# A change to a kernel

A Trainium2 kernel in raw Bass. Each change is traced through the code before it is run; then its result is given, and at the end why.

## The inputs

From the reference program:

~~~python
D_MODEL = 1024
BATCH = 1
SEQ = 512
DEPTH = 1
DEC_BATCH = 8
DEC_SEQ = 4
PAST_LEN = 2048
PAGE_SIZE = 128
HEAD_DIM = 64
N_MLSTM_HEADS = 8
N_NSA_HEADS = 8
N_KV_HEADS = 2
GQ = N_NSA_HEADS // N_KV_HEADS
MLSTM_W = N_MLSTM_HEADS * HEAD_DIM
NSA_W = N_NSA_HEADS * HEAD_DIM
MIX_WIDTH = MLSTM_W + NSA_W
KV_W = N_KV_HEADS * HEAD_DIM
MLSTM_CHUNK = 64
MLSTM_CONV = 4
CMP_BLOCK = 32
SEL_BLOCK = 64
SEL_TOPK = 16
WINDOW = 512
NSA_QBLOCK = 64
N_BUCKETS = 32
MAX_DISTANCE = 128
D_FF = 2688
FFN_CONV = 3
ALPHA = (2.0 * DEPTH) ** 0.25
BETA = (8.0 * DEPTH) ** -0.25
LN_EPS = 1e-5
IN_SIZES = (2 * MLSTM_W, MLSTM_W, MLSTM_W, N_MLSTM_HEADS, N_MLSTM_HEADS,
            NSA_W, KV_W, KV_W, KV_W, KV_W, KV_W, KV_W, 3 * N_NSA_HEADS)
IN_WIDTH = sum(IN_SIZES)
kernel_name = "hymba_mlstm_nsa_convffn_decode_step"
~~~

The reference program's inputs, by name, type and shape:

~~~text
x_prompt: float32 [1, 512, 1024]
x_sample: float32 [8, 4, 1024]
cache_nsa_kv: float32 [160, 128, 4, 2, 64]
cache_win_kv: float32 [8, 512, 2, 2, 64]
state_mlstm_c: float32 [8, 8, 64, 64]
state_mlstm_n: float32 [8, 8, 64]
state_mlstm_m: float32 [8, 8]
state_mlstm_conv: float32 [8, 3, 1024]
state_ffn_conv: float32 [8, 2, 5376]
page_table: int32 [8, 16]
w_in: float32 [1024, 3368]
b_in: float32 [3368]
mlstm_conv_w: float32 [4, 1024]
mlstm_conv_b: float32 [1024]
mlstm_norm_w: float32 [512]
nsa_pool_w: float32 [2, 32, 2]
rel_bias: float32 [32, 8]
w_out: float32 [1024, 1024]
ln1_w: float32 [1024]
ln1_b: float32 [1024]
w_up: float32 [1024, 5376]
b_up: float32 [5376]
ffn_conv_w: float32 [3, 5376]
ffn_conv_b: float32 [5376]
w_down: float32 [2688, 1024]
b_down: float32 [1024]
ln2_w: float32 [1024]
ln2_b: float32 [1024]
~~~

## The kernel

This version passes the check below. Parts that the changes do not touch are left out, as marked.

~~~python
import math
from contextlib import ExitStack
import numpy as np
import concourse.bass as bass
from concourse import mybir
F32 = mybir.dt.float32
F32R = mybir.dt.float32r
I32 = mybir.dt.int32
ALU = mybir.AluOpType
ACT = mybir.ActivationFunctionType
AX = mybir.AxisListType.X
D = 1024
KD = D // 128
T = 512
QT = T // 128
NB, TS = 8, 4
# ... lines 17 to 19 left out
NT = T + NS
HALF = T // 2
H, HD = 8, 64
# ... lines 23 to 36 left out
PAIRS, LAG = QT * 2 * GQ, 2
# ... lines 38 to 49 left out
Z_MQ, Z_MK, Z_MO, Z_MV = 11, 15, 19, 23
# ... lines 51 to 57 left out
COL, NCOL = table(("b_in", ZT), ("mconv_w", 32), ("mconv_b", 8), ("norm_w", 4), ("ln1_w", 8), ("ln1_b", 8),
                  ("b_up", UP), ("fconv_w", 3 * UP), ("fconv_b", UP), ("b_down", 8), ("ln2_w", 8), ("ln2_b", 8))
C128, NC128 = table(("ident", 128), ("causal", 128), ("avg", 128), ("ones", 128), ("hblk", 8), ("onehot", 580),
# ... lines 61 to 68 left out
def constants():
    f = np.float32
    p = np.arange(128)
    c = {"ident": np.eye(128), "causal": np.where(p[None, :] >= p[:, None], 0, NEG), "avg": np.full((128, 128), 1 / D),
# ... lines 73 to 146 left out
TURN = {b: n for n, b in enumerate(b for half in decode_halves() for b in score_sets_of(*half) + bundles_of(*half))}
BUNDLE = {b: n for n, b in enumerate(b for half in decode_halves() for b in bundles_of(*half))}
# ... lines 149 to 159 left out
def layer(nc, a):
    with ExitStack() as ctx:
# ... lines 162 to 165 left out
        def large(suffix, dt):
            return [(name + suffix, shape, dt) for name, shape in (
# ... lines 168 to 171 left out
                ("mixt", [128, KD, NT]),
# ... lines 173 to 176 left out
        xt, zt, wring, whi_f, mixt, arena = (sb(*t) for t in large("", F32))
# ... lines 178 to 196 left out
        var = sb("var", [128, 32])
        epsc = sb("epsc", [128, 1])
# ... lines 199 to 205 left out
        bank = [q4[i // 2][:, i % 2, :] for i in range(8)]
# ... lines 207 to 212 left out
        def vec(name, i, p0=0, p1=128):
            n = COL[name][0] + i
            return col[p0:p1, n:n + 1]
# ... lines 216 to 218 left out
        ident, causal, avg, ones = k128("ident"), k128("causal"), k128("avg"), k128("ones")
        tv = arena[:, 0:2080].rearrange("p (i h c) -> p i h c", i=QT, h=H)
        tk = arena[:, 2080:4640].rearrange("p (i c) -> p i c", i=QT + 1)
        tkv = arena[:, 4640:7200].rearrange("p (i k c) -> p i k c", i=QT + 1, k=4)
        tb = arena[:, 7200:11296].rearrange("p (h x) -> p h x", h=H)
        flat_mixt = mixt[:, :, :].rearrange("p k c -> p (k c)")
# ... lines 225 to 229 left out
        ctv = smem[:, 0:2048].rearrange("p (c n) -> p c n", c=4)
# ... lines 231 to 235 left out
        rows = mixt[0:40, 0:4, :].rearrange("p k c -> p (k c)")[:, 0:2048].rearrange("p (s c) -> p s c", s=2)
        hc = zt[:, Z_MV:Z_MV + 4, :].rearrange("p k c -> p (k c)")[:, 0:2048].rearrange("p (j h d) -> p j h d", j=4, h=H)
# ... lines 238 to 248 left out
        qm = flat_nq[:, 0:1152].rearrange("p (t b x) -> p t b x", t=4, b=NB)
# ... lines 250 to 279 left out
        s32 = flat_nq[0:32, 1152:1312]
# ... lines 281 to 306 left out
        xt_lo, mixt_lo, zt_lo = xt_r, mixt_r, zt_r
        arena_hi = wide(arena_r)
        mix_hi = [arena_r[:, n:n + 4 * NT].rearrange("p (k c) -> p k c", k=4) for n in (0, 4640)]
# ... lines 310 to 319 left out
        x_hi, x_lo, m_hi, m_lo = sem("x_hi"), sem("x_lo"), sem("m_hi"), sem("m_lo")
# ... lines 321 to 334 left out
        ml_st, ml_ce, ml_v, ml_cb, ml_n, ml_wv = (sem(n) for n in ("ml_st", "ml_ce", "ml_v", "ml_cb", "ml_n", "ml_wv"))
        ml_sd, ml_hn, ml_t, ml_mx = (sem(n) for n in ("ml_sd", "ml_hn", "ml_t", "ml_mx"))
        sd_in, sd_pe, sd_dve, sd_x, sd_e, sd_at = (sem(n) for n in ("sd_in", "sd_pe", "sd_dve", "sd_x", "sd_e", "sd_at"))
        sd_int, sd_iv, sd_hn, sd_vx, sd_u, sd_cn = (sem(n) for n in ("sd_int", "sd_iv", "sd_hn", "sd_vx", "sd_u", "sd_cn"))
        sd_end, sd_qz, sd_qm, sd_sc, sd_cm = (sem(n) for n in ("sd_end", "sd_qz", "sd_qm", "sd_sc", "sd_cm"))
# ... lines 340 to 387 left out
        def bc(ap, n):
            return ap.unsqueeze(len(ap.shape)).broadcast_to(list(ap.shape) + [n])
# ... lines 390 to 393 left out
        def high(eng, out, src):
            return eng.activation(out, src, ACT.Copy)
        def low(eng, out, src, hi):
            return eng.tensor_tensor(out, src, hi.bitcast(F32), ALU.subtract)
        def split_hi(act, i):
# ... lines 399 to 402 left out
            high(act, whi[:, i % 2, 0:w], wring[:, i % RING, 0:w]).then_inc(w_hi, 1)
        def split_lo(dve, i):
            dve.wait_ge(w_hi, i + 1)
            w = ITEMS[i][2]
            low(dve, wring_r[:, i % RING, 0:w], wring[:, i % RING, 0:w],
# ... lines 408 to 484 left out
        def _(sp):
# ... lines 486 to 510 left out
            for n in range(ZT):
# ... lines 512 to 518 left out
                if n == Z_MO + 1:
# ... lines 520 to 528 left out
            sp.dma_start(ctv, a["ct"]).then_inc(sd_in, 16)
            sp.dma_start(ntv, a["nt"]).then_inc(sd_in, 16)
# ... lines 531 to 533 left out
            sp.wait_ge(np_mx, QT)
            sp.dma_start(n0, a["n0"]).then_inc(sd_in, 16)
            sp.wait_ge(ml_ce, QT)
            sp.dma_start(a["out_c_p"], carried[:, QT % 2]).then_inc(st_cp, 16)
            sp.wait_ge(ml_mx, 4)
# ... lines 539 to 542 left out
            sp.dma_start(a["out_m_s"], s32[:, 24:32]).then_inc(stored, 16)
# ... lines 544 to 548 left out
            sp.dma_start(a["out_c_s"], ctv).then_inc(st_cs, 16)
# ... lines 550 to 568 left out
        def _(pool):
# ... lines 570 to 588 left out
            for s in range(2):
                pool.tensor_copy(by_block(rows[0:8, s]).rearrange("p (q t) c -> p q t c", q=2),
                                 bc(by_head(ident[0:8, 0:8]), 128)).then_inc(ml_rc, 1)
            pool.wait_ge(ml_rc, 2)
            def masked_rows(c):
# ... lines 594 to 596 left out
                pool.tensor_tensor(by_block(rows[32:40, c % 2]).rearrange("p (q t) c -> p q t c", q=2),
                                   gm_neg[:, 128 * c:128 * c + 128].unsqueeze(1).unsqueeze(1).broadcast_to([8, 2, 4, 128]),
                                   bc(by_head(ident[32:40, 32:40]), 128), ALU.mult).then_inc(ml_r, 1)
# ... lines 600 to 607 left out
            pool.wait_ge(tok_k_ev, 2 * (QT + 1))
            pool.wait_ge(stored, 16 * 3)
            for i in range(QT):
                pool.wait_ge(tok_v_ev, i + 1)
                pool.tensor_tensor(wv[:, i, :, :], tv[:, i, :, :], bc(emp[:, 64 + 8 * i:72 + 8 * i], HD + 1),
# ... lines 613 to 616 left out
            pool.memset(qm, 0.0).then_inc(sd_qz, 1)
            pool.wait_ge(sd_sc, 2)
            pool.wait_ge(sd_in, 48)
            pool.wait_ge(sd_int, 2)
            for t in range(4):
                c3 = ctv[:, t, :].rearrange("p (b e) -> p b e", b=NB)
                pool.tensor_tensor(c3, c3, bc(scb[:, 8 * t:8 * t + 8], HD), ALU.mult).then_inc(sd_cm, 1)
# ... lines 624 to 632 left out
        def _(act):
            def link(ins):
                step(act, "act", ins)
            act.dma_start(col[:, :], a["cols"]).then_inc(consts, 16)
            def x_high(k):
                act.wait_ge(xin[k // 2], 16)
                high(act, arena_hi[:, k, :], xt[:, k, :]).then_inc(x_hi, 1)
# ... lines 640 to 651 left out
            def conv_rows(m):
# ... lines 653 to 660 left out
                act.activation(u[:, 3:515].rearrange("p (c t) -> p c t", c=2), q4[n % 2][:, :, 0:HALF],
                               ACT.Identity, bias=vec("b_in", n))
                act.activation(us[:, :, 3:7], q4[n % 2][:, 1, HALF:HALF + NS].rearrange("p (b t) -> p b t", b=NB),
                               ACT.Identity, bias=vec("b_in", n)).then_inc(z_act, 1)
            def sigmoid_rows(n):
                if n == Z_G:
                    dst, src, b = gsig[:, :], q4[n % 2][G_N:G_N + 24], vec("b_in", n, G_N, G_N + 24)
                else:
                    dst, src, b = zt[:, n, :], q4[n % 2], vec("b_in", n)
                act.activation(dst[:, 0:T].rearrange("p (c t) -> p c t", c=2), src[:, :, 0:HALF],
                               ACT.Sigmoid, bias=b)
                act.activation(dst[:, T:NT], src[:, 1, HALF:HALF + NS], ACT.Sigmoid, bias=b).then_inc(z_act, 1)
# ... lines 673 to 704 left out
            def window_exp(g):
                act.wait_ge(nw_x, g + 1)
                act.activation(sw, sw, ACT.Exp, bias=st[:, 0:1], accum_out=st[:, 1:2]).then_inc(nw_e, 1)
            def cmp_exp_d(p):
                act.wait_ge(nc_x, p + 1)
                act.activation(pc, pc, ACT.Exp, bias=st[:, 4:5], accum_out=st[:, 5:6]).then_inc(nc_e, 1)
# ... lines 711 to 714 left out
            def selected_exp(p):
                act.wait_ge(ns_x, p + 1)
                act.activation(score[:, p, :], score[:, p, :], ACT.Exp, bias=st[:, 8:9],
# ... lines 718 to 758 left out
            for n in range(ZT):
# ... lines 760 to 764 left out
                for _, half in steps[0:1]:
                    decode_half(*half)
                if n == Z_G:
                    act.wait_ge(consts, NCONST)
                if n == Z_G or Z_MO <= n < Z_MO + 4:
# ... lines 770 to 772 left out
                for _, half in steps[1:2]:
                    decode_half(*half)
                if Z_MQ < n <= Z_MQ + 8:
                    silu(n - Z_MQ - 1)
                if n == 1:
                    act.wait_ge(g_pre, 1)
                    link(act.activation(lnb[:, :], gf, ACT.Abs))
                    link(act.activation(lnb[:, :], lnb[:, :], ACT.Exp, scale=-1.0))
                    act.activation(lnb[:, :], lnb[:, :], ACT.Ln, bias=1.0).then_inc(g_ln, 1)
# ... lines 782 to 784 left out
                if n == 4:
# ... lines 786 to 788 left out
                    act.activation(emp[:, 0:32], gcol[:, 32:64], ACT.Exp, scale=-1.0)
                    act.activation(emp[:, 64:160], emp[:, 64:160], ACT.Exp).then_inc(g_em, 1)
                for _, half in steps[2:]:
                    decode_half(*half)
            def token_columns(i):
                n = 128 if i < QT else NS
                act.wait_ge(tok_t, 3 * i + 2)
                act.activation(tk[0:n, i, :], bank[3][0:n, :], ACT.Copy, scale=QS).then_inc(tok_k_ev, 1)
# ... lines 797 to 807 left out
            def probs(m):
                w, slot = 128 * (m // 8) + 128, m % 3
                act.wait_ge(np_x, m + 1)
                for g in range(NG):
                    v = pb[:, slot, g, 0:w]
                    act.activation(v, v, ACT.Exp, bias=mxs[:, 4 + slot, g:g + 1],
# ... lines 814 to 819 left out
                    act.wait_ge(np_t, NG * m + g + 1)
                    act.activation(ptb[:, m % 2, g, 0:w], bank[4 + g][:, 0:w], ACT.Copy).then_inc(np_te, 1)
            for m in range(PAIRS + LAG):
                i, c = m // 8, m % 8
                if m < 2:
                    for n in ((0, 1, 2), (3, 4))[m]:
                        token_columns(n)
                if m == 2:
                    act.wait_ge(np_kv, 1)
                    act.activation(kcp, bank[6][:, 0:16], ACT.Copy).then_inc(np_kvs, 1)
                if 2 < m < 4 * QT + 2 and m % 4 == 3:
                    act.wait_ge(ml_x, (m - 3) // 4 + 1)
                    act.activation(wx, wx, ACT.Exp).then_inc(ml_w, 1)
                if m >= LAG:
                    probs_t(m - LAG)
                if m < PAIRS:
                    probs(m)
                if m < PAIRS and c == 5:
                    cmp_exp(i)
                if m >= 8 and c == 0:
                    cmp_probs_t(i - 1)
            act.wait_ge(ml_n, QT)
            act.activation(var[:, :], var[:, :], ACT.Sqrt, bias=epsc[:, :], scale=1.0 / HD).then_inc(ml_sd, 1)
            act.wait_ge(np_mx, QT)
            for k in range(4):
                high(act, mix_hi[1][:, k, :], mixt[:, 4 + k, :]).then_inc(m_hi, 1)
            for i in range(2):
                split_hi(act, I_OUT + i)
            act.wait_ge(sd_x, 1)
            act.activation(gmk, gmk, ACT.Exp)
            act.wait_ge(sd_x, 2)
            act.activation(s32[:, 64:96], s32[:, 32:64], ACT.Exp).then_inc(sd_e, 1)
            act.wait_ge(sd_pe, 5)
            act.activation(at_sb, bank[4][0:32, 0:256], ACT.Copy).then_inc(sd_at, 1)
# ... lines 854 to 861 stand in the diff
                shift = norm_rows[n][0]
                act.activation(shift[:, 0:T].rearrange("p (c t) -> p c t", c=2), q4[2][:, :, 0:HALF], ACT.Copy, scale=float(KD))
                act.activation(shift[:, T:NT], q4[2][:, 1, HALF:HALF + NS], ACT.Copy, scale=float(KD)).then_inc(ln_act, 1)
            def squared(base, m):
                act.wait_ge(ln_d, shifted_rows(base // KD, m))
                if m >= 2:
                    act.wait_ge(ln_a, (KD - 1) * (base // KD) + m - 1)
                act.activation(norm_rows[base // KD][2 if m == 0 else 3], xt[:, m, :], ACT.Square).then_inc(ln_q, 1)
            def raw_high(m):
                act.activation(raw_hi[:, m, 0:NT], xt[:, m, :], ACT.Identity, scale=vec("ln1_w", m)).then_inc(rw_hi, 1)
            def root(n):
                act.wait_ge(ln_dve, 2 * n + 1)
                act.activation(tok5[:, :], tok5[:, :], ACT.Sqrt, bias=epsc[:, :]).then_inc(ln_act, 1)
            for m in range(KD):
                if m == 1:
                    shifted(0)
                    squared(0, 0)
                    raw_high(0)
                    high(act, raw_hi[:, :, NT], col[:, COL["ln1_w"][0]:COL["ln1_w"][0] + KD])
                    high(act, raw_hi[:, :, NT + 1], col[:, COL["ln1_b"][0]:COL["ln1_b"][0] + KD]).then_inc(rw_hi, 1)
# ... lines 882 to 892 left out
            def gated_hi(i):
                act.wait_ge(f_done, i + 1)
                high(act, f_hi_of(i), zt[:, i, :]).then_inc(f_hi, 1)
            for n in range(UP):
# ... lines 897 to 914 left out
                act.activation(u[:, 2:514], t[:, 0:T], ACT.Identity, bias=b, scale=-1.0)
                act.activation(us[:, :, 2:6], t[:, T:NT].rearrange("p (b t) -> p b t", b=NB), ACT.Identity,
                               bias=b, scale=-1.0).then_inc(f_u, 1)
                act.wait_ge(f_u, n + 1)
                act.activation(tf[:, n % 4, 0:560], u[:, 0:560], ACT.Identity, bias=vec("fconv_b", n),
                               scale=vec("fconv_w", n)).then_inc(f_one, 1)
# ... lines 921 to 941 left out
            act.activation(s4[:, 0:1], epsc[:, :], ACT.Sqrt)
            root(1)
            for m in range(KD):
                act.wait_ge(ln_u, m + 1)
                act.activation(xt[:, m, :], xt[:, m, :], ACT.Identity, bias=vec("ln2_b", m),
                               scale=vec("ln2_w", m)).then_inc(ln_y, 1)
        @block.vector
        def _(dve):
            def link(ins):
                step(dve, "dve", ins)
            def x_low(k):
                dve.wait_ge(x_hi, k + 1)
                low(dve, xt_lo[:, k, :], xt[:, k, :], arena_hi[:, k, :]).then_inc(x_lo, 1)
# ... lines 955 to 960 left out
            dve.memset(epsc[:, :], EPS)
            def rows_conv(m):
# ... lines 963 to 966 left out
                link(dve.tensor_scalar(t, u[:, 0:568], vec("mconv_w", m), vec("mconv_b", m), ALU.mult, ALU.add))
                for j in range(1, 3):
                    link(dve.scalar_tensor_tensor(out=t, in0=u[:, j:568 + j], scalar=vec("mconv_w", 8 * j + m),
# ... lines 970 to 973 left out
                dve.scalar_tensor_tensor(out=t, in0=u[:, 3:571], scalar=vec("mconv_w", 24 + m),
                                         in1=t, op0=ALU.mult, op1=ALU.add).then_inc(conv_done, 1)
            def rows_out(n):
                dve.wait_ge(w_used, n + 1)
                s2 = QS if Z_NQ <= n < Z_NQ + 4 else 1.0
                dve.tensor_scalar(zt[:, n, 0:T].rearrange("p (c t) -> p c t", c=2), q4[n % 2][:, :, 0:HALF],
                                  vec("b_in", n), s2, ALU.add, ALU.mult)
                dve.tensor_scalar(zt[:, n, T:NT], q4[n % 2][:, 1, HALF:HALF + NS], vec("b_in", n), s2,
                                  ALU.add, ALU.mult).then_inc(z_dve, 1)
            def gates_in():
                dve.wait_ge(w_used, Z_G + 1)
                dve.wait_ge(gl_set, 2)
                for dst, p in ((gi, G_I), (gf, G_F)):
                    src, b = q4[Z_G % 2][p:p + 8], vec("b_in", Z_G, p, p + 8)
# ... lines 988 to 999 left out
            def gate_maxima():
# ... lines 1001 to 1003 left out
                dve.tensor_tensor(ga[:, 512:544].rearrange("p (c h) -> p c h", h=H), bc(gm[:, 127:T:128], H),
                                  ident[0:8, 0:8].unsqueeze(1).broadcast_to([8, QT, H]), ALU.mult)
# ... lines 1006 to 1044 left out
            def gate_over_sum(g, k, c):
                link(dve.reciprocal(st[:, c + 2:c + 3], st[:, c + 1:c + 2]))
# ... lines 1047 to 1091 left out
            def select(p):
# ... lines 1093 to 1100 left out
                for u in range(QUADS):
                    s3 = score[:, p, 512 * u:512 * u + 512].rearrange("p (n c) -> p n c", n=8)
                    dve.tensor_tensor_reduce(out=s3, in0=s3, in1=bc(left[:, 8 * u:8 * u + 8], PAST // NBLK), scale=1.0,
# ... lines 1104 to 1151 left out
            for n in range(ZT):
                for _, half in HALVES[n]:
                    decode_half(*half)
# ... lines 1155 to 1173 left out
            def token_columns(i):
                dve.wait_ge(tok_t, 3 * i + 1)
                if i < QT:
# ... lines 1177 to 1179 left out
            def cmp_scores(i):
# ... lines 1181 to 1192 left out
                dve.tensor_tensor(v, v, bc(cmx, n), ALU.subtract).then_inc(np_cx, 1)
            def cmp_probs(i):
# ... lines 1195 to 1198 left out
                link(dve.reciprocal(gsc, den[:, 0:8]))
                link(dve.tensor_tensor(gsc, gsc, gcol[:, 96 + 24 * i:104 + 24 * i], ALU.mult))
                dve.tensor_tensor(v, v, bc(gsc, 4 * i + 4), ALU.mult).then_inc(np_cp, 1)
            def logits(m):
# ... lines 1203 to 1207 left out
                for g in range(NG):
                    ins = dve.tensor_tensor_reduce(out=pb[:, slot, g, 0:w], in0=bank[g][:, 0:w],
                                                   in1=tb[:, GQ * g + j, 384 - 128 * i:512], scale=1.0, scalar=-3e38,
# ... lines 1211 to 1213 left out
            def gated(m):
                i, k, j, slot = m // 8, m // 4 % 2, m % 4, m % 3
                dve.wait_ge(np_e, NG * m + 2)
                link(dve.reciprocal(dens[:, 4 + slot, :], dens[:, slot, :]))
# ... lines 1218 to 1221 left out
            def mixed(i):
                dve.wait_ge(np_pv, 8 * i + 8)
                dve.tensor_copy(mixt[:, 4:8, 128 * i:128 * i + 128],
# ... lines 1225 to 1232 left out
            def carry(c):
# ... lines 1234 to 1239 left out
                link(dve.tensor_tensor(comb, by_token_row(0, 260, 4), bc(by_head(emp[:, 96 + 8 * c:104 + 8 * c]), HD + 1),
                                       ALU.mult))
                link(dve.tensor_tensor(made, kept, bc(rescale[:, 4 * c:4 * c + 4].rearrange("p (b t) -> p b t", b=2), HD + 1),
# ... lines 1243 to 1249 left out
            def divided(c):
# ... lines 1251 to 1260 left out
                link(dve.reciprocal(r, d))
                hv = hc[:, c, :, :].rearrange("p (t q) d -> p q t d", q=2)
                ins = dve.tensor_tensor(hv, num[:, :, :, 0:HD], bc(r, HD), ALU.mult)
# ... lines 1264 to 1268 left out
            def centred_heads(c):
                hv, s8 = hc[:, c, :, :], s4[:, 0:8]
                link(dve.tensor_reduce(s8, hv, AX, ALU.add))
                link(dve.scalar_tensor_tensor(out=hv, in0=bc(s8, HD), scalar=-1.0 / HD, in1=hv,
                                              op0=ALU.mult, op1=ALU.add))
            def head_variance(c):
                link(dve.tensor_tensor(sq, hc[:, c, :, :], hc[:, c, :, :], ALU.mult))
                dve.tensor_reduce(var[:, 8 * c:8 * c + 8], sq, AX, ALU.add).then_inc(ml_n, 1)
# ... lines 1277 to 1283 left out
            for g in range(GROUPS):
                dve.tensor_copy(mixt[:, 4:8, T + 16 * g:T + 16 * g + 16], mixd[:, g])
            dve.wait_ge(prep, 3)
            dve.wait_ge(tb_in, 16)
            for m in range(PAIRS + 2):
                i, c = m // 8, m % 8
                if c == 3 and i >= 1:
                    mixed(i - 1)
                if m < PAIRS:
                    logits(m)
                if 1 <= m <= PAIRS:
                    gated(m - 1)
                if m < 2:
                    for n in ((0, 1, 2), (3, 4))[m]:
                        token_columns(n)
                if m == 2:
                    dve.wait_ge(np_kv, 1)
                    dve.tensor_tensor(vblk, bank[7][:, 0:HD].unsqueeze(1).broadcast_to([128, H, HD]),
                                      bc(k128("hblk"), HD), ALU.mult).then_inc(np_kvs, 1)
                if m < PAIRS and c == 4:
                    cmp_scores(i)
                if m < PAIRS and c == 6:
                    cmp_probs(i)
                if 2 <= m < 4 * QT + 2:
                    mlstm[(m - 2) % 4]((m - 2) // 4)
                if 6 <= m < 4 * QT + 6 and m % 4 == 2:
# ... lines 1310 to 1329 stand in the diff
            link(dve.tensor_tensor(G_, gcol[0:32, 72:80], F_, ALU.subtract))
            g3 = gd.rearrange("p (h s) -> p h s", h=H)
            w3 = gmk.rearrange("p (h s) -> p h s", h=H)
            dve.tensor_tensor(g3, bc(G_, 32), ident[0:32, 0:32].unsqueeze(1).broadcast_to([32, 8, 32]),
                              ALU.mult).then_inc(sd_dve, 1)
            dve.wait_ge(sd_pe, 2)
            link(dve.tensor_tensor(w3, bank[7][0:32, 64:320].rearrange("p (h s) -> p h s", h=H),
                                   k32("maskb").unsqueeze(1).broadcast_to([32, 8, 32]), ALU.add))
            link(dve.tensor_reduce(M_, w3, AX, ALU.max))
            dve.tensor_tensor(M_, M_, m0, ALU.max).then_inc(sd_dve, 1)
            dve.wait_ge(sd_dve, 2)
            dve.tensor_tensor(w3, w3, bc(M_, 32), ALU.subtract).then_inc(sd_x, 1)
            link(dve.tensor_tensor(MT, F_, M_, ALU.add))
            dve.tensor_tensor(X1, m0, M_, ALU.subtract)
            dve.tensor_scalar(XN, MT, -1.0, None, ALU.mult)
            dve.wait_ge(sd_pe, 4)
            dve.tensor_tensor(X3, G_, bank[7][0:32, 8:16], ALU.subtract)
            dve.tensor_tensor(X4, m0, bank[7][0:32, 8:16], ALU.subtract).then_inc(sd_x, 1)
            dve.wait_ge(sd_e, 1)
# ... lines 1349 to 1351 left out
            dve.tensor_tensor(gd[:, 0:64].rearrange("p (h b) -> p h b", h=H), bc(SCE, NB),
                              k32("selb").unsqueeze(1).broadcast_to([32, H, NB]), ALU.mult)
            dve.tensor_tensor(wvs.rearrange("p (h d) -> p h d", h=H), tvs.rearrange("p (h d) -> p h d", h=H),
                              bc(WKE, HD), ALU.mult)
            dve.tensor_tensor(wks.rearrange("p (h d) -> p h d", h=H), tk[0:32, QT, :].rearrange("p (h d) -> p h d", h=H),
                              bc(WKE, HD), ALU.mult).then_inc(sd_dve, 1)
            dve.wait_ge(sd_dve, 4)
            def expand(h):
                if h >= 4:
                    dve.wait_ge(sd_u, h - 3)
                dve.tensor_tensor(vexp[:, h % 4, :].rearrange("p (b e) -> p b e", b=NB),
                                  wvs[:, HD * h:HD * h + HD].unsqueeze(1).broadcast_to([32, NB, HD]),
                                  bc(k32("bm"), HD), ALU.mult).then_inc(sd_vx, 1)
            dve.tensor_reduce(DN, aa.rearrange("p (h s) -> p h s", h=H), AX, ALU.add)
            q8 = tmp[:, 0, :].rearrange("p (h b) -> p h b", h=H)
            link(dve.tensor_tensor(q8, bank[5][0:32, 256:320].rearrange("p (h b) -> p h b", h=H),
                                   k32("bm").unsqueeze(1).broadcast_to([32, 8, 8]), ALU.mult))
            link(dve.tensor_reduce(QN, q8, AX, ALU.add))
# ... lines 1370 to 1378 stand in the diff
                split_lo(dve, I_OUT + i)
            for c in range(2):
                dve.wait_ge(sd_int, c + 1)
                out = inter.rearrange("p (t c) d -> p c t d", c=2)[:, c]
                wi = WI.rearrange("p (t c) -> p c t", c=2)[:, c]
                dve.tensor_tensor(out, bank[2 + c][0:32, 0:256].rearrange("p (t d) -> p t d", t=4), bc(wi, HD),
                                  ALU.mult).then_inc(sd_iv, 1)
            dve.wait_ge(sd_iv, 2)
            dve.wait_ge(sd_pe, 6)
            link(dve.tensor_tensor(hcs, inter, bank[6][0:32, :].rearrange("p (h d) -> p h d", h=H), ALU.add))
            dve.wait_ge(sd_dve, 5)
            link(dve.tensor_scalar(T1, DN, -1.0, None, ALU.mult))
            link(dve.tensor_tensor(T1, T1, DN, ALU.max))
            link(dve.tensor_tensor(T1, T1, EM, ALU.max))
            link(dve.reciprocal(T1, T1))
            link(dve.tensor_tensor(hcs, hcs, bc(T1, HD), ALU.mult))
            link(dve.tensor_reduce(T1, hcs, AX, ALU.add))
            link(dve.scalar_tensor_tensor(out=hcs, in0=bc(T1, HD), scalar=-1.0 / HD, in1=hcs,
                                          op0=ALU.mult, op1=ALU.add))
            link(dve.tensor_tensor(sqs, hcs, hcs, ALU.mult))
            dve.tensor_reduce(VS, sqs, AX, ALU.add).then_inc(sd_hn, 1)
            dve.wait_ge(sd_pe, 7)
            for c in range(2):
                p = slice(64 * c, 64 * c + 64)
                dve.tensor_copy(scb[p].rearrange("p (t b) -> p t b", t=4),
                                bank[7][p, 320:384].rearrange("p (t c b) -> p c t b", t=4, c=2)[:, c]).then_inc(sd_sc, 1)
            link(dve.tensor_copy(sc8[:, :], bank[7][0:8, 384:392]))
            dve.wait_ge(sd_at, 2)
            link(dve.reciprocal(VS, VS))
            dve.tensor_tensor(hcs, hcs, bc(VS, HD), ALU.mult).then_inc(sd_hn, 1)
            dve.wait_ge(sd_pe, 9)
            for t in range(4):
                last = dve.scalar_tensor_tensor(out=mixt[:, t, T:NT], in0=bank[4][:, 32 * t:32 * t + 32],
# ... lines 1412 to 1419 stand in the diff
            n3 = n0.rearrange("p (h d) -> p h d", h=H)
            link(dve.tensor_tensor(n3, n3, bc(sc8[:, :], HD), ALU.mult))
            dve.wait_ge(sd_pe, 8)
            dve.tensor_tensor(n3, n3, bank[5][0:8, :].rearrange("p (h d) -> p h d", h=H), ALU.add).then_inc(sd_end, 1)
            def state_added(t):
                dve.wait_ge(sd_cm, t + 1)
                dve.wait_ge(sd_u, 2 * t + 2)
                dve.tensor_tensor(ctv[:, t, :], ctv[:, t, :], bank[6 + t % 2], ALU.add).then_inc(sd_cn, 1)
            def residual(base, m):
                t = xt[:, m, :]
                if base == 0:
                    if m == 0:
                        dve.wait_ge(xin2, 16 * KD)
                    else:
                        link(dve.scalar_tensor_tensor(out=t, in0=t, scalar=ALPHA, in1=norm_rows[0][0], op0=ALU.mult,
                                                      op1=ALU.subtract))
                else:
                    link(dve.tensor_tensor(t, raw_lo[:, m, 0:NT].bitcast(F32), raw_hi[:, m, 0:NT].bitcast(F32), ALU.add))
                    link(dve.tensor_tensor(t, t, rstd, ALU.mult))
                    link(dve.scalar_tensor_tensor(out=t, in0=mean, scalar=vec("ln1_w", m), in1=t, op0=ALU.mult,
                                                  op1=ALU.subtract))
                    link(dve.tensor_scalar(t, t, -ALPHA, var[:, m:m + 1], ALU.mult, ALU.add))
# ... lines 1442 to 1468 left out
            def raw_low(m):
                dve.wait_ge(rw_hi, m + 1 if m == 0 else m + 2)
                dve.scalar_tensor_tensor(out=raw_lo[:, m, 0:NT], in0=xt[:, m, :], scalar=vec("ln1_w", m),
                                         in1=raw_hi[:, m, 0:NT].bitcast(F32), op0=ALU.mult,
                                         op1=ALU.subtract).then_inc(rw_lo, 1)
            def variance(n):
                dve.wait_ge(ln_pe, pe_stat(n, "tokens"))
                link(dve.tensor_copy(var[:, 8:13], bank[6][:, 0:5]))
                link(dve.tensor_tensor(var[:, 8:13], var[:, 8:13], var[:, 8:13], ALU.mult))
                dve.tensor_tensor(tok5[:, :], bank[7][:, 0:5], var[:, 8:13], ALU.subtract).then_inc(ln_dve, 1)
            def inverse(n):
                dve.wait_ge(ln_act, act_stat(n, "root"))
                link(dve.reciprocal(tok5[:, :], tok5[:, :]))
                dg = scaled[0]
                dve.tensor_tensor(by_block(dg[:, 0:T]), ident.unsqueeze(1).broadcast_to([128, 4, 128]),
                                  bc(tok5[:, 0:4], 128), ALU.mult)
                dve.tensor_tensor(dg[:, T:NT], ident[:, 128 - NS:128], tok5[:, 4:5].broadcast_to([128, NS]),
                                  ALU.mult).then_inc(ln_dve, 1)
            for m in range(KD):
                if m == 1:
# ... lines 1489 to 1491 left out
                    for c, name in ((NT, "ln1_w"), (NT + 1, "ln1_b")):
                        low(dve, raw_lo[:, :, c], col[:, COL[name][0]:COL[name][0] + KD], raw_hi[:, :, c])
# ... lines 1494 to 1508 left out
            def gated_lo(i):
                dve.wait_ge(f_hi, i + 1)
                low(dve, zt_lo[:, i, :], zt[:, i, :], f_hi_of(i)).then_inc(f_lo, 1)
# ... lines 1512 to 1519 left out
            def scaled_rows(n):
# ... lines 1521 to 1527 left out
                dve.tensor_scalar(rowsum[:, n % 2:n % 2 + 1], p[:, 1, HALF + NS + 1:HALF + NS + 2], vec("b_up", n), None,
# ... lines 1529 to 1535 left out
            def convolved(n):
                dve.wait_ge(f_one, n + 1)
                u, t = uf[:, n % 4, :], tf[:, n % 4, 0:560]
                link(dve.scalar_tensor_tensor(out=t, in0=u[:, 1:561], scalar=vec("fconv_w", UP + n),
                                              in1=t, op0=ALU.mult, op1=ALU.add))
                dve.scalar_tensor_tensor(out=t, in0=u[:, 2:562], scalar=vec("fconv_w", 2 * UP + n),
# ... lines 1542 to 1557 left out
            dve.tensor_scalar(var[:, 0:8], col[:, COL["ln1_b"][0]:COL["ln1_b"][0] + KD], ALPHA, None, ALU.mult)
            link(dve.tensor_tensor(mean, mean, rstd, ALU.mult))
            link(dve.tensor_tensor(var[:, 0:8], var[:, 0:8], col[:, COL["b_down"][0]:COL["b_down"][0] + KD], ALU.add))
# ... lines 1561 to 1595 left out
        def _(pe):
# ... lines 1597 to 1639 left out
            def window_keys(g, i):
                t = bundle("keys", g, i)
                for w in range(2):
                    chunk = on_chip(g, i, w)
                    for k in range(2):
                        mm = pe.transpose(t[:, 256 * w + 128 * k:256 * w + 128 * k + 128], chunk[:, 128 * k:128 * k + 128],
                                          ident)
                mm.then_inc(nd_t, 1)
            def page_keys(g, i):
                t = bundle("keys", g, i)
                for k in range(4):
                    mm = pe.transpose(t[:, 128 * k:128 * k + 128], on_chip(g, i, k)[:, 256:384], ident)
                mm.then_inc(nd_t, 1)
            def compress(g, i):
# ... lines 1654 to 1656 left out
                for e in range(2):
                    for h in range(NG):
                        for k in range(4):
                            pg = pages[:, ring_item(g, i, k) % PAGE_RING, 128 * e + 64 * h:128 * e + 64 * h + 64]
                            mm = pe.matmul(bank[4][32 * k:32 * k + 32, 128 * s + 64 * e:128 * s + 64 * e + 64],
                                           wslide[:, e, h, 12 - 4 * u:44 - 4 * u], pg, start=(i == 0 and e == 0 and h == 0),
                                           stop=(u == QUADS - 1), skip_group_check=True)
# ... lines 1664 to 1678 left out
            def new_values():
                pe.wait_ge(z_dve, Z_WV)
                t = bundle("new_values")
                pe.transpose(t[0:32, 0:128], zt[:, Z_SV, T:NT], ident)
                pe.transpose(t[0:32, 128:256], zt[:, Z_WV, T:NT], ident).then_inc(nd_t, 1)
            def cmp_keys_t(p):
                t = bundle("cmp_keys", p)
                pe.wait_ge(nd_ce, p + 1)
                for s in range(SG):
                    mm = pe.transpose(t[:, 128 * s:128 * s + 128], craw[:, s].rearrange("p e c -> p (e c)"), ident)
# ... lines 1689 to 1696 left out
            def window_t(g, new):
                pe.wait_ge(nw_p, g + 1)
                t = bundle("window", g, new)
                if new:
                    mm = pe.transpose(t[0:32, 0:128], sw[:, 512:544], ident)
                else:
                    for k in range(4):
                        mm = pe.transpose(t[:, 128 * k:128 * k + 128], sw[:, 128 * k:128 * k + 128], ident)
                mm.then_inc(nd_t, 1)
            def output(s, probs, v, start=False, stop=False):
                return pe.matmul(bank[7][ROWS * s:ROWS * s + ROWS, 0:128], probs[:, ROWS * s:ROWS * s + ROWS], v,
                                 start=start, stop=stop, skip_group_check=True)
# ... lines 1709 to 1720 left out
            def importance_t(p):
# ... lines 1722 to 1725 left out
                pe.transpose(t[:, 128:256], pext, ident).then_inc(nd_t, 1)
# ... lines 1727 to 1730 left out
            def selected_t(p, k):
                pe.wait_ge(ns_p, 5 * p + k + 1)
                t = bundle("selected", p, k)
                if k < 4:
                    for c in range(4):
                        mm = pe.transpose(t[:, 128 * c:128 * c + 128], score[:, p, 512 * k + 128 * c:512 * k + 128 * c + 128],
                                          ident)
                else:
                    mm = pe.transpose(t[0:32, 0:128], score[:, p, PAST:SCW], ident)
# ... lines 1740 to 1752 left out
            def output_t(p):
                pe.wait_ge(nd_oc, p + 1)
                pe.transpose(bank[7][:, 128:256], osb, ident).then_inc(nd_o, 1)
# ... lines 1756 to 1807 left out
            for n in range(ZT):
# ... lines 1809 to 1819 left out
                def gates_turned():
                    pe.wait_ge(rel_sb, 1)
                    pe.wait_ge(g_rdy, 1)
                    for i in range(QT):
                        pe.transpose(b6[:, 8 * i:8 * i + 8], gi[:, 128 * i:128 * i + 128], ident[0:8, 0:8])
                        pe.transpose(b6[:, 32 + 8 * i:40 + 8 * i], lnb[:, 128 * i:128 * i + 128], ident[0:8, 0:8])
                        pe.transpose(b6[:, 248 + 8 * i:256 + 8 * i], gm[:, 128 * i:128 * i + 128], ident[0:8, 0:8])
                    pe.matmul(b6[:, 216:248], ones[0:8, :], ga[:, 512:544], start=True, stop=True)
                    pe.transpose(b6[0:32, 72:80], gi[:, T:NT], ident[0:8, 0:8])
                    pe.transpose(b6[0:32, 80:88], gf[:, T:NT], ident[0:8, 0:8])
                    pe.wait_ge(z_act, 1)
                    for i in range(QT + 1):
                        c = 128 if i < QT else NS
                        mm = pe.transpose(b6[0:c, 96 + 24 * i:120 + 24 * i], gsig[:, 128 * i:128 * i + c], ident[0:24, 0:24])
# ... lines 1834 to 1843 left out
                project(q4[n % 2], n, 1, by_k(arena_hi), by_k(xt_lo), KD, x_lo if n == 0 else None,
                        [(3, gates_turned, ())] if n == 4 else [(at, decode_half, half) for at, half in HALVES[n]])
# ... lines 1846 to 1851 left out
            def token_columns(i):
                n = 128 if i < QT else NS
                for b, tiles, free, at in ((2, range(Z_MV, Z_MV + 4), tok_v_ev, i),
# ... lines 1855 to 1858 left out
                    for c, t in enumerate(tiles):
                        mm = pe.transpose(bank[b][0:n, 128 * c:128 * c + 128], zt[:, t, 128 * i:128 * i + n], ident)
                    mm.then_inc(tok_t, 1)
            def cmp_keys_and_values():
                pe.wait_ge(tok_v_ev, QT + 1)
                pe.wait_ge(tok_k_ev, 2 * QT + 2)
                pe.wait_ge(g_col, 1)
                for i in range(QT):
                    for g in range(NG):
                        p = slice(64 * g, 64 * g + 64)
                        pe.matmul(b6[p, 4 * i:4 * i + 4], tkv[:, i, 0, p], wkey[:, g, :], start=True, stop=True)
                        mm = pe.matmul(b7[p, 0:HD], wrep[:, g, 16 - 4 * i:80 - 4 * i], tkv[:, i, 1, p], start=(i == 0), stop=(i == QT - 1))
# ... lines 1871 to 1884 left out
            def cmp_transposed(i):
                pe.wait_ge(np_cp, i + 1)
                pe.transpose(b7[:, 128:256], scp.rearrange("p h c -> p (h c)"), ident).then_inc(np_ct, 1)
            def output(i, h, v, probs, start=False, stop=False):
                p, j = slice(64 * (h // 4), 64 * (h // 4) + 64), h % 4
                return pe.matmul(bank[6][p, 128 * j:128 * j + 128], v, probs, start=start, stop=stop,
                                 skip_group_check=True)
# ... lines 1892 to 1906 left out
            def transposed(m):
                for g in range(NG):
# ... lines 1909 to 1911 left out
                    for kk in range(m // 8 + 1):
                        mm = pe.transpose(bank[4 + g][:, 128 * kk:128 * kk + 128],
                                          pb[:, m % 3, g, 128 * kk:128 * kk + 128], ident)
# ... lines 1915 to 1930 left out
            def exponents(c):
# ... lines 1932 to 1934 left out
                else:
                    pe.wait_ge(tok_v_ev, QT + 1)
                    pe.wait_ge(tok_k_ev, 2 * QT + 2)
# ... lines 1938 to 1951 left out
                    for t in range(4):
                        for q in range(2):
                            p = slice(64 * q, 64 * q + 64)
                            mm = pe.matmul(bank[2 + q][:, 65 * t:65 * t + 65], zt[p, Z_MQ + t, token_rows(c)],
                                           carried[p, c % 2, t, :], start=True, stop=True)
                mm.then_inc(ml_st, 1)
            def scores(c):
                pe.wait_ge(ml_ce, c + 1)
                for t in range(4):
                    for q in range(2):
                        p = slice(64 * q, 64 * q + 64)
                        mm = pe.matmul(bank[2 + q][:, 128 * t:128 * t + 128], zt[p, Z_MK + t, token_rows(c)],
                                       zt[p, Z_MQ + t, token_rows(c)], start=True, stop=True)
                mm.then_inc(ml_s, 1)
            def values(c):
                pe.wait_ge(ml_a, c + 1)
                for t in range(4):
                    for q in range(2):
# ... lines 1970 to 1975 stand in the diff
                if m < PAIRS:
                    scores_n(m)
                if m == 0:
                    for n in range(3):
                        token_columns(n)
                if m == 1:
                    for n in range(3, QT + 1):
                        token_columns(n)
# ... lines 1984 to 1989 stand in the diff
                    values_n(m - LAG - 1)
                if LAG <= m < PAIRS + LAG:
                    transposed(m - LAG)
                if m < PAIRS and c == 3:
                    cmp_scores(i)
# ... lines 1995 to 2013 stand in the diff
                if h == 1:
                    step(pe, "pe", mm)
                q = zt[half(h), Z_MQ + h // 2, T:NT]
# ... lines 2017 to 2038 stand in the diff
                               tvs[:, HD * h:HD * h + HD], start=True, stop=True)
            mm.then_inc(sd_pe, 1)
            pe.wait_ge(sd_dve, 4)
            pe.matmul(b7[:, 320:384], ones[0:32, :], gd[:, 0:64], start=True, stop=True)
            pe.matmul(b7[0:8, 384:392], k32("selb"), s32[:, 80:88], start=True, stop=True).then_inc(sd_pe, 1)
            pe.wait_ge(sd_dve, 5)
            pe.matmul(b5[0:8, :], k32("bm"), wks, start=True, stop=True).then_inc(sd_pe, 1)
            def state_update(h):
                t = h // 2
                pe.wait_ge(sd_vx, h + 1)
                if t >= 2:
                    pe.wait_ge(sd_cn, t - 1)
                pe.matmul(bank[6 + t % 2][half(h), :], tk[0:32, QT, HD * h:HD * h + HD], vexp[:, h % 4, :],
                          start=True, stop=True).then_inc(sd_u, 1)
            def decode_rows():
                pe.wait_ge(sd_hn, 2)
                for t in range(4):
                    mm = pe.transpose(b4[:, 32 * t:32 * t + 32], hcs[:, 2 * t:2 * t + 2, :].rearrange("p h d -> p (h d)"),
                                      ident[0:32, 0:32])
# ... lines 2058 to 2061 left out
            def token_means(src, out, first=True, last=True):
                for j, t in enumerate((0, 128, 256, 384, NT - 128)):
                    mm = pe.matmul(out[:, j:j + 1], src[:, t:t + 128], avg[:, 0:1], start=(first and j == 0), stop=last,
                                   skip_group_check=True)
# ... lines 2066 to 2078 left out
            def out_tile(m):
# ... lines 2080 to 2085 left out
                project(q4[m % 2], I_OUT + m, 1, lambda n: mix_hi[1 - n // 4][:, n % 4, :], lambda n: mixt_lo[:, (n + 4) % KD, :], KD, m_lo if m == 0 else None,
# ... lines 2087 to 2099 left out
            pe.wait_ge(ml_mx, 4)
# ... lines 2101 to 2227 left out
~~~

## The check

Each version is built for the chip and then run in the instruction-level simulator with its race detector on. The run must end, and the outputs must be finite and agree with the reference within bounds. A version can fail by a data race, a semaphore race, a deadlock, NaN or inf, wrong values, a read of memory that it has not written, or a refusal by the build. The simulator fills memory that was never written with NaN and refuses most reads of bytes that still belong to an earlier tile. The race detector takes semaphore waits and drains, with what follows from them, as order. Queue order serves between TensorE's matmuls and transposes, except in the row-tile case below; on another engine it does not order a compute instruction's write after an earlier compute instruction's read, whatever the distance. It also counts as data races, when nothing orders them, two engines on one PSUM bank and 32-partition quadrant, reads included; two matmuls from different row tiles of one tiling mode into one bank and quadrant; and two Pool instructions in which different Q7 cores both read or both write the same 16 partitions, the cores being counted from each operand's start partition. A wait on an engine's compute instruction covers its earlier compute instructions. Most reads of SBUF or PSUM bytes last written under another tensor's name are refused, padding included.

## Change 1, to the kernel above

~~~diff
--- before.py
+++ after.py
@@ -854,8 +854,7 @@
             act.wait_ge(sd_hn, 1)
             act.activation(s32[:, 120:128], s32[:, 120:128], ACT.Sqrt, bias=epsc[0:32, :], scale=1.0 / HD).then_inc(sd_at, 1)
             act.wait_ge(sd_end, 1)
-            for k in range(4):
-                high(act, mix_hi[0][:, k, :], mixt[:, k, :]).then_inc(m_hi, 1)
+            high(act, mix_hi[0][:, :, T:NT], mixt[:, 0:4, T:NT]).then_inc(m_hi, 1)
             def shifted(n):
                 act.wait_ge(ln_pe, pe_stat(n, "first"))
                 act.wait_ge(stored, 16 * 4)
@@ -1310,20 +1309,26 @@
                     centred_heads((m - 6) // 4)
                 if 6 <= m < 4 * QT + 6 and m % 4 == 3:
                     head_variance((m - 7) // 4)
+                c = m - 22
+                if c == 0:
+                    dve.wait_ge(ml_sd, 1)
+                    link(dve.reciprocal(var[:, :], var[:, :]))
+                if 0 <= c < QT:
+                    dve.tensor_tensor(hc[:, c, :, :], hc[:, c, :, :], bc(var[:, 8 * c:8 * c + 8], HD),
+                                      ALU.mult).then_inc(ml_hn, 1)
+                t = m - 27
+                if 0 <= t < 4:
+                    dve.wait_ge(ml_t, t + 1)
+                    dve.scalar_tensor_tensor(out=mixt[:, t, 0:T], in0=bank[2 + t % 2], scalar=vec("norm_w", t),
+                                             in1=zt[:, Z_MO + t, 0:T], op0=ALU.mult, op1=ALU.mult).then_inc(ml_mx, 1)
+            for n in range(4):
+                dve.wait_ge(m_hi, n + 1)
+                low(dve, mixt_lo[:, n, 0:T], mixt[:, n, 0:T], mix_hi[0][:, n, 0:T])
             mixed(QT - 1)
-            dve.wait_ge(ml_sd, 1)
-            link(dve.reciprocal(var[:, :], var[:, :]))
-            dve.tensor_tensor(hc[:, :, :, :].rearrange("p j h d -> p (j h) d"),
-                              hc[:, :, :, :].rearrange("p j h d -> p (j h) d"), bc(var[:, :], HD),
-                              ALU.mult).then_inc(ml_hn, 1)
-            for t in range(4):
-                dve.wait_ge(ml_t, t + 1)
-                dve.scalar_tensor_tensor(out=mixt[:, t, 0:T], in0=bank[t % 2], scalar=vec("norm_w", t),
-                                         in1=zt[:, Z_MO + t, 0:T], op0=ALU.mult, op1=ALU.mult).then_inc(ml_mx, 1)
-            s = lambda c: s32[:, 8 * c:8 * c + 8]
             dve.wait_ge(sd_qz, 1)
             dve.tensor_copy(qm[:, :, :, 0:TS], zt[:, Z_MQ:Z_MQ + 4, T:NT].rearrange("p t (b q) -> p t b q", b=NB)) \
                 .then_inc(sd_qm, 1)
+            s = lambda c: s32[:, 8 * c:8 * c + 8]
             F_, G_, M_, MT, X1, X3, X4, XN, WI, WKE, SCE, EM, DN, QN, T1, VS = (s(c) for c in range(16))
             dve.wait_ge(sd_pe, 1)
             link(dve.tensor_copy(F_, bank[7][0:32, 0:8]))
@@ -1370,9 +1375,8 @@
             link(dve.tensor_tensor(QN, QN, WI, ALU.mult))
             dve.tensor_tensor(DN, DN, QN, ALU.add).then_inc(sd_dve, 1)
             def mixed_low(n):
-                dve.wait_ge(m_hi, n + 1)
-                h, k = (1, n) if n < 4 else (0, n - 4)
-                low(dve, mixt_lo[:, 4 * h + k, :], mixt[:, 4 * h + k, :], mix_hi[h][:, k, :]).then_inc(m_lo, 1)
+                dve.wait_ge(m_hi, 4 + n + 1)
+                low(dve, mixt_lo[:, 4 + n, :], mixt[:, 4 + n, :], mix_hi[1][:, n, :]).then_inc(m_lo, 1)
             for n in range(4):
                 mixed_low(n)
             for i in range(2):
@@ -1412,8 +1416,8 @@
                                                 scalar=vec("norm_w", t), in1=zt[:, Z_MO + t, T:NT],
                                                 op0=ALU.mult, op1=ALU.mult)
             last.then_inc(sd_end, 1)
-            for n in range(4, KD):
-                mixed_low(n)
+            dve.wait_ge(m_hi, KD + 1)
+            low(dve, mixt_lo[:, 0:4, T:NT], mixt[:, 0:4, T:NT], mix_hi[0][:, :, T:NT]).then_inc(m_lo, 4)
             for h in range(4):
                 expand(h)
             dve.wait_ge(sd_in, 48)
@@ -1970,6 +1974,14 @@
                         mm = pe.matmul(bank[2 + q][:, 65 * t:65 * t + 65], wx[:, 512 * q + 128 * t:512 * q + 128 * t + 128],
                                        tv[:, c, 2 * t + q, :], start=True, stop=True)
                 mm.then_inc(ml_v, 1)
+            def turned_heads(t):
+                pe.wait_ge(ml_hn, QT)
+                if t >= 2:
+                    pe.wait_ge(ml_mx, t - 1)
+                for j in range(QT):
+                    mm = pe.transpose(bank[2 + t % 2][:, 128 * j:128 * j + 128],
+                                      hc[:, j, 2 * t:2 * t + 2, :].rearrange("p h d -> p (h d)"), ident)
+                mm.then_inc(ml_t, 1)
             mlstm = (exponents, states, scores, values)
             for m in range(PAIRS + LAG + 1):
                 i, c = m // 8, m % 8
@@ -1984,6 +1996,8 @@
                     cmp_keys_and_values()
                 if 2 <= m < 4 * QT + 2:
                     mlstm[(m - 2) % 4]((m - 2) // 4)
+                if 26 <= m < 30:
+                    turned_heads(m - 26)
                 if m >= 8 and c == 2:
                     cmp_values(i - 1)
                 if m >= LAG + 1:
@@ -1995,19 +2009,24 @@
                 if m < PAIRS and c == 7:
                     cmp_transposed(i)
             pe.wait_ge(np_mx, QT)
-            pe.wait_ge(ml_hn, 1)
-            for t in range(4):
-                if t >= 2:
-                    pe.wait_ge(ml_mx, t - 1)
-                for j in range(QT):
-                    mm = pe.transpose(bank[t % 2][:, 128 * j:128 * j + 128],
-                                      hc[:, j, 2 * t:2 * t + 2, :].rearrange("p h d -> p (h d)"), ident)
-                mm.then_inc(ml_t, 1)
             b7, b5, b4 = bank[7], bank[5], bank[4]
             half = lambda h: slice(64 * (h % 2), 64 * (h % 2) + 64)
+            def carried_values(t):
+                pe.wait_ge(sd_qm, 1)
+                pe.wait_ge(sd_in, 48)
+                for b in range(NB):
+                    for c in range(2):
+                        mm = pe.matmul(bank[2 + c][0:32, HD * t:HD * t + HD],
+                                       qm[half(c), t].rearrange("p b x -> p (b x)")[:, 32 * b:32 * b + 32],
+                                       ctv[half(c), t, HD * b:HD * b + HD], start=(t == 0 and b == 0),
+                                       stop=(b == NB - 1), skip_group_check=True)
+                        if t == 3 and b == NB - 1:
+                            mm.then_inc(sd_int, 1)
             pe.matmul(b7[0:32, 0:8], k32("trib"), gcol[0:32, 80:88], start=True, stop=True).then_inc(sd_pe, 1)
+            carried_values(0)
             pe.wait_ge(sd_dve, 1)
             pe.matmul(b7[0:32, 64:320], ones[0:32, 0:32], gd, start=True, stop=True).then_inc(sd_pe, 1)
+            carried_values(1)
             pe.wait_ge(ml_n, QT)
             pe.wait_ge(sd_in, 48)
             for h in (0, 2, 4, 6, 1, 3, 5, 7):
@@ -2017,22 +2036,14 @@
                 pe.matmul(b5[0:32, 32 * h:32 * h + 32], q, zt[half(h), Z_MK + h // 2, T:NT], start=True, stop=True)
                 mm = pe.matmul(b5[0:32, 256 + 8 * h:264 + 8 * h], q, ntv[half(h), h // 2, :], start=True, stop=True)
             mm.then_inc(sd_pe, 1)
+            carried_values(2)
             pe.wait_ge(sd_dve, 2)
             pe.matmul(b7[0:32, 8:16], k32("selend"), s32[:, 16:24], start=True, stop=True).then_inc(sd_pe, 1)
+            carried_values(3)
             pe.wait_ge(sd_dve, 3)
             for h in range(H):
                 mm = pe.transpose(b4[0:32, 32 * h:32 * h + 32], aa[:, 32 * h:32 * h + 32], ident[0:32, 0:32])
             mm.then_inc(sd_pe, 1)
-            pe.wait_ge(sd_qm, 1)
-            for t in range(4):
-                for b in range(NB):
-                    for c in range(2):
-                        mm = pe.matmul(bank[2 + c][0:32, HD * t:HD * t + HD],
-                                       qm[half(c), t].rearrange("p b x -> p (b x)")[:, 32 * b:32 * b + 32],
-                                       ctv[half(c), t, HD * b:HD * b + HD], start=(t == 0 and b == 0),
-                                       stop=(b == NB - 1), skip_group_check=True)
-                        if t == 3 and b == NB - 1:
-                            mm.then_inc(sd_int, 1)
             pe.wait_ge(sd_at, 1)
             for h in range(H):
                 mm = pe.matmul(b6[0:32, HD * h:HD * h + HD], at_sb[:, 32 * h:32 * h + 32],
~~~

### Trace

1. The hunks, in order.
 - ACT, after `sd_end`: four `high` calls on `mix_hi[0][:, k, :]` (four `m_hi` increments) become one on columns `T:NT` (one increment).
 - DVE pair loop: gains the reciprocal of `var`, per-chunk scaling of `hc` with `ml_hn`, and `mixt[:, t, 0:T]` from `bank[2 + t % 2]` with `ml_mx`. After the loop come four `low` calls behind `m_hi`, ahead of `mixed(QT - 1)`. The old block after `mixed` goes, `ml_sd` wait included, and `s` moves below `sd_qm`.
 - DVE `mixed_low`: now waits `m_hi` at `4 + n + 1` and covers rows 4 to 7.
 - DVE tail: one `low` on `T:NT` behind `m_hi` at `KD + 1`, adding 4 to `m_lo`.
 - PE: `turned_heads` is defined and called at m = 26 to 29, on banks 2 and 3.
 - PE tail: the old transposes and their `ml_hn` wait go, and `carried_values(0..3)` is spread between the decode matmuls.

2. ACT hunk, increment count. The printed `m_hi` increments are `high(act, mix_hi[1][:, k, :], mixt[:, 4 + k, :]).then_inc(m_hi, 1)` for k = 0..3, and the changed call. Before, 4 + 4 = 8 fitted the old waits, whose largest was n + 1 = 8 at n = 7. After, the printed total is 4 + 1 = 5. The hunk header is `-854,8 +854,7`, with no offset before it, so nothing was inserted earlier on ACT. No other hunk calls `high`.

3. DVE pair loop, trip numbers. `PAIRS` = 4·2·4 = 32 and the loop runs m = 0..33. `c = m - 22` is 0..3 at m = 22..25, and `t = m - 27` is 0..3 at m = 27..30. `head_variance` runs at m = 7, 11, 15 and 19, so `ml_n` has its four increments by m = 19. At m = 22 the body issues `logits(22)`, `gated(21)`, `cmp_probs(2)` since c of the pair is 6, and then `dve.wait_ge(ml_sd, 1)`.

4. Who increments `ml_sd`, and can that happen while DVE stands at m = 22? The printed producer on ACT is
 `act.wait_ge(ml_n, QT)`
 `act.activation(var[:, :], var[:, :], ACT.Sqrt, ...).then_inc(ml_sd, 1)`.
 It stands after ACT's own `for m in range(PAIRS + LAG)`, that is after 34 trips. No hunk moves it into that loop. In the old code DVE asked for `ml_sd` only after its whole pair loop, so ACT could finish first.

5. Can ACT finish its loop with DVE blocked? ACT's `probs(m)` starts with `act.wait_ge(np_x, m + 1)`, and `if m < PAIRS: probs(m)` calls it up to m = 31. The producer increment of `np_x` is among the left-out lines after `logits`. `logits(m)` fills `pb[:, slot, g, 0:w]`, which `probs` then exponentiates in place, so each trip needs its own `logits(m)`. DVE has issued `logits(0)` to `logits(22)` when it stops, enough for `np_x` = 23. ACT at m = 23 wants 24. `logits(23)` follows the blocked wait in DVE's program. ACT therefore stops at m = 23, before the Sqrt, and DVE waits for that Sqrt. The cycle does not depend on timing.

6. Is there a second source of `ml_sd`? An earlier increment would have made the passing code's wait worthless, since DVE then reads `var` for `reciprocal` after ACT's Sqrt in place. None is printed. The cycle stands.

7. The four new `low` calls, taken as if step 5 were absent. n = 0 waits for `m_hi` ≥ 1, and this stands before `mixed(QT - 1)`. ACT's first printed `m_hi` increment follows `act.wait_ge(np_mx, QT)`. `mixed(i)` writes `mixt[:, 4:8, 128 * i:...]`. Its increment line is left out, but `np_mx` at QT is what ACT demands before splitting those rows, so the fourth must follow `mixed(3)`. DVE waits for ACT and ACT for DVE: a second cycle.

8. The same calls, operands. They read `mix_hi[0][:, n, 0:T]` for rows 0 to 3. After the change the printed writer of `mix_hi[0]` covers only columns `T:NT`. The prompt-column high parts have no printed writer under this change, so the count of step 2 and the data are missing together.

9. `mixed_low` and tail waits. `mixed_low(0)` to `(3)` want `m_hi` of 5, 6, 7 and 8, and the tail wants `KD + 1` = 9. Five increments are printed. The numbers 4 + 4 + 1 = 9 fit a design with four prompt-row `high` calls in ACT's loop, which the diff does not contain. `mixed_low(1)` could not be passed, and the last ACT increment itself lies behind `sd_end`, which DVE raises later. This is a third block on the same path. The `m_lo` sum of 4 + 4 = 8 is unchanged.

10. `turned_heads` on PE. At m = 26, `pe.wait_ge(ml_hn, QT)` matches the four per-chunk increments at DVE m = 22..25. t = 0 and 1 use banks 2 and 3. t = 2 waits `ml_mx` ≥ 1, after DVE read bank 2, and t = 3 waits `ml_mx` ≥ 2. The last earlier mLSTM use of those banks is `values(3)` at m = 17, whose result DVE consumes before the chunk's `hc` scaling. The bank reuse closes, but the wait is never met because DVE is held by step 5.

11. `carried_values`. It writes banks 2 and 3, partitions 0 to 31, behind `sd_qm`. DVE raises `sd_qm` after its four reads of those banks, and a wait on an engine's compute instruction covers its earlier compute instructions. The row halves c = 0 and 1 go to different banks. `start` is set only at t = 0, b = 0, so the one clear precedes all columns. As the Trainium skill's PSUM page states, later matmuls without the first flag overwrite where bits are clear and add where set, which suits b accumulating per column range. `sd_int` still comes at t = 3. The moved `s` is defined before its use in the `F_, G_` line. These places close.

12. Weighing. The earliest fault is DVE at m = 22 waiting for `ml_sd`, whose only printed producer sits behind ACT's whole loop, which needs DVE's `logits(23)`. It is certain on every schedule. Steps 7 and 9 would also stop the run later. Missing high parts could never reach an output. The forecast is a hang, found as a stopped simulation.

Verdict before the run: it deadlocks (chance of passing: 2 in 100).

### Result

The version deadlocked.

~~~text
DeadlockException: Deadlock detected!
simulate(): machine quiescent with 44 timeline(s) still parked — deadlock:
  core 0 I-11621: parked on SemWait { wait: SyncWait { sync_type: semaphore, id: 184, ant_name: Some("np_x"), wait_mode: sem_ge_imm, wait_value: Some(24), wait_reg: None }, receive_overhead_ns: 29 }
  core 0 I-2205: parked on SemWait { wait: SyncWait { sync_type: semaphore, id: 196, ant_name: Some("np_mx"), wait_mode: sem_ge_imm, wait_value: Some(4), wait_reg: None }, receive_overhead_ns: 0 }
  core 0 I-4502: parked on SemWait { wait: SyncWait { sync_type: semaphore, id: 191, ant_name: Some("np_pv"), wait_mode: sem_ge_imm, wait_value: Some(32), wait_reg: None }, receive_overhead_ns: 35 }
[cut]
~~~

## Trying a fix

Step 5 found it: `np_x` at 24 is what ACT's `probs(23)` wants, as DVE stands at `ml_sd` in trip 22. `np_mx` at 4 and `np_pv` at 32 are downstream. The message is cut. Steps 7 to 9 name the missing prompt-row highs, mended too.

~~~diff
--- before.py
+++ after.py
@@ -839,6 +839,10 @@
                 if m >= 8 and c == 0:
                     cmp_probs_t(i - 1)
-            act.wait_ge(ml_n, QT)
-            act.activation(var[:, :], var[:, :], ACT.Sqrt, bias=epsc[:, :], scale=1.0 / HD).then_inc(ml_sd, 1)
+                if m == 21:
+                    act.wait_ge(ml_n, QT)
+                    act.activation(var[:, :], var[:, :], ACT.Sqrt, bias=epsc[:, :], scale=1.0 / HD).then_inc(ml_sd, 1)
+                if 28 <= m < 32:
+                    act.wait_ge(ml_mx, m - 27)
+                    high(act, mix_hi[0][:, m - 28, 0:T], mixt[:, m - 28, 0:T]).then_inc(m_hi, 1)
             act.wait_ge(np_mx, QT)
             for k in range(4):
~~~

The Sqrt at ACT trip 21 needs DVE only to trip 21 and releases DVE at 22. The highs at trips 28 to 31 need DVE trips 27 to 30, and `m_hi` becomes 4 + 4 + 1 = 9. The risk is the earlier write of `mix_hi[0]` over the `tv` columns and the first 64 of `tk`. PE's last printed reads precede `turned_heads`, so `ml_mx` orders them, but a left-out resident of those columns could still object. A pass is likely. Chance of passing: 80 in 100.

The patched version passed the check.

The run confirms the Sqrt at ACT trip 21 and the four highs together, but tests neither alone; the patched version was not run on a chip. It cures the fault, adds no needless order, and keeps the interleaving that the change wanted. The end of ACT trip 20 would also do for the Sqrt. The forecast covers PE's reads of `tv`, but Pool reads `tv` too, ordered partly by left-out lines.

## Why change 1 failed

The deciding rule comes from the code: two in-order streams deadlock when each waits for an instruction that the other issues later. The Trainium skill's page on debugging hangs lists unsatisfiable semaphore waits as a cause, so a chip would hang too (not run). Before the change, DVE asked for `ml_sd` only after its own pair loop, when every `logits` trip that ACT's loop needed had been issued.

The trace in hindsight. The forecast was right. Step 5 decided it with "ACT at m = 23 wants 24"; the message prints a wait on `np_x` for that value, without naming the engine. It rested on the left-out `np_x` increment, and the value 24 supports one increment per `logits` trip. The printed part of the message does not show DVE's wait for `ml_sd`; the cycle is read from the code. Step 10 also relied on left-out lines for DVE's reading of banks 2 and 3.

The extra blocks of steps 7 and 9 were not reached in the failing run. The patched version has neither, because its added `high` calls supply four increments inside ACT's loop.

To carry over. When a wait moves into a loop that runs in step with another engine's loop, check on which trip that engine issues the increment, and whether reaching it needs anything that the waiting engine issues after the wait, in the same trip or a later one.
